# Feed-forward phase: when the vector engine forms each group's gated activation relative to the down-projection accumulation

A Trainium2 kernel in raw Bass, reviewed for correctness before it was run.

## The reference

~~~python
import jax, jax.numpy as jnp
from jax import lax
import numpy as np
D_MODEL = 1024
BATCH = 1
SEQ = 1024
DEPTH = 2
GRID_W = 64
CTX_LEN = 256
N_EVEN = (DEPTH + 1) // 2
N_ODD = DEPTH // 2
N_MOD = 6
EPS = 1e-6
POOL_WINDOWS = (2, 4, 8, 16)
N_POOL = 4
POOL_GROUP = 3 * D_MODEL // 16
POOL_WIDTH = N_POOL * POOL_GROUP
FOURIER_WIDTH = D_MODEL // 4
AB_WIDTH = POOL_WIDTH + FOURIER_WIDTH
HEAD_DIM = 64
N_Q_HEADS = D_MODEL // 128
N_KV_HEADS = N_Q_HEADS // 4
GQA_GROUP = N_Q_HEADS // N_KV_HEADS
WINDOW = 128
BLOCK = 128
ROPE_THETA = 10000.0
RWKV_HEADS = D_MODEL // 128
RWKV_WIDTH = RWKV_HEADS * HEAD_DIM
DECAY_LORA = 64
AAA_LORA = 64
GATE_LORA = 128
GN_EPS = 64e-5
ATT_WIDTH = N_Q_HEADS * HEAD_DIM
KV_WIDTH = N_KV_HEADS * HEAD_DIM
CD_SIZES = (ATT_WIDTH, KV_WIDTH, KV_WIDTH, 3 * RWKV_WIDTH, DECAY_LORA, AAA_LORA, GATE_LORA)
CD_WIDTH = 2560
CD_OUT = ATT_WIDTH + RWKV_WIDTH
D_FF = 2816
kernel_name = 'hybrid_pool_fourier_swa_rwkv7_dit'
def _rmsnorm(x, g):
    xf = x.astype(jnp.float32)
    y = xf * lax.rsqrt(jnp.mean(xf * xf, axis=-1, keepdims=True) + EPS)
    return (y * g.astype(jnp.float32)).astype(x.dtype)
def _modulate(x, shift, scale):
    return x * (1 + scale) + shift
def _dwconv3(x, w):
    xp = jnp.pad(x, ((0, 0), (1, 1), (0, 0)))
    return xp[:, :-2] * w[0] + xp[:, 1:-1] * w[1] + xp[:, 2:] * w[2]
def _split_sizes(t, sizes):
    out, start = [], 0
    for s in sizes:
        out.append(t[..., start:start + s])
        start += s
    return out
def _pool_minus_self(x, window):
    T = x.shape[1]
    left = window // 2
    right = window - 1 - left
    xf = x.astype(jnp.float32)
    cs = jnp.pad(jnp.cumsum(xf, axis=1), ((0, 0), (1, 0), (0, 0)))
    t = jnp.arange(T)
    lo = jnp.maximum(t - left, 0)
    hi = jnp.minimum(t + right + 1, T)
    mean = (cs[:, hi] - cs[:, lo]) / (hi - lo).astype(jnp.float32)[None, :, None]
    return (mean - xf).astype(x.dtype)
def _ab_mixer(u, w_in, pool_w, pool_scale, fourier_w, w_out):
    B, T, _ = u.shape
    z = u @ w_in
    za, zb = z[..., :POOL_WIDTH], z[..., POOL_WIDTH:]
    groups = jnp.split(za, N_POOL, axis=-1)
    pooled = jnp.stack([_pool_minus_self(g, w) for g, w in zip(groups, POOL_WINDOWS)], axis=2)
    ya = jnp.einsum('btgc,gcd->btgd', pooled, pool_w).reshape(B, T, POOL_WIDTH) * pool_scale
    spec = jnp.fft.fft2(zb.astype(jnp.float32), axes=(1, 2), norm='ortho').real
    yb = spec.astype(z.dtype) @ fourier_w
    return jnp.concatenate([ya, yb], axis=-1) @ w_out
def _axial_rope(x, pos_row, pos_col):
    half = HEAD_DIM // 2
    inv = ROPE_THETA ** (-jnp.arange(0, half, 2, dtype=jnp.float32) / half)
    xf = x.astype(jnp.float32)
    def rot(xs, pos):
        ang = pos.astype(jnp.float32)[:, None] * inv[None, :]
        cos = jnp.cos(ang)[None, :, None, :]
        sin = jnp.sin(ang)[None, :, None, :]
        x1, x2 = xs[..., :half // 2], xs[..., half // 2:]
        return jnp.concatenate([x1 * cos - x2 * sin, x2 * cos + x1 * sin], axis=-1)
    out = jnp.concatenate([rot(xf[..., :half], pos_row), rot(xf[..., half:], pos_col)], axis=-1)
    return out.astype(x.dtype)
def _sink_attend(q, ks, vs, masks, sink):
    B, Q, HK, G, _ = q.shape
    scale = HEAD_DIM ** -0.5
    logits = []
    for kt, m in zip(ks, masks):
        s = jnp.einsum('bqhgd,bkhd->bhgqk', q, kt).astype(jnp.float32) * scale
        if m is not None:
            s = jnp.where(m, s, -jnp.inf)
        logits.append(s)
    logits.append(jnp.broadcast_to(sink.reshape(HK, G, 1, 1).astype(jnp.float32), (B, HK, G, Q, 1)))
    p = jax.nn.softmax(jnp.concatenate(logits, axis=-1), axis=-1)
    outs, off = [], 0
    for vt in vs:
        K = vt.shape[1]
        outs.append(jnp.einsum('bhgqk,bkhd->bqhgd', p[..., off:off + K].astype(vt.dtype), vt))
        off += K
    out = outs[0]
    for o in outs[1:]:
        out = out + o
    return out
def _window_attention(q, k, v, kc, vc, sink):
    B, T = q.shape[:2]
    nb = T // BLOCK
    pad = ((0, 0), (BLOCK, BLOCK), (0, 0), (0, 0))
    kp, vp = jnp.pad(k, pad), jnp.pad(v, pad)
    qg = q.reshape(B, T, N_KV_HEADS, GQA_GROUP, HEAD_DIM)
    offs_q = jnp.arange(BLOCK)
    offs_k = jnp.arange(3 * BLOCK)
    def one_block(i):
        start = i * BLOCK
        q_i = lax.dynamic_slice_in_dim(qg, start, BLOCK, axis=1)
        k_i = lax.dynamic_slice_in_dim(kp, start, 3 * BLOCK, axis=1)
        v_i = lax.dynamic_slice_in_dim(vp, start, 3 * BLOCK, axis=1)
        qpos = start + offs_q
        kpos = start - BLOCK + offs_k
        m = (jnp.abs(kpos[None, :] - qpos[:, None]) <= WINDOW) & (kpos >= 0)[None, :] & (kpos < T)[None, :]
        return _sink_attend(q_i, [k_i, kc], [v_i, vc], [m, None], sink)
    o = lax.map(one_block, jnp.arange(nb))
    return jnp.moveaxis(o, 0, 1).reshape(B, T, ATT_WIDTH)
def _rwkv_prepare(rkv, wl, al, conv_w, w0, w2, a0, a2, k_k, k_a):
    B, T, _ = rkv.shape
    f32 = jnp.float32
    heads = lambda t: t.reshape(B, T, RWKV_HEADS, HEAD_DIM)
    r, k, v = jnp.split(_dwconv3(rkv, conv_w).astype(f32), 3, axis=-1)
    kk = heads(k * k_k)
    kk = kk * lax.rsqrt(jnp.sum(kk * kk, axis=-1, keepdims=True) + EPS)
    dirs = []
    for d in range(2):
        w_log = -jax.nn.softplus(-(w0[d] + jnp.tanh(wl.astype(f32)) @ w2[d])) - 0.5
        decay = jnp.exp(-jnp.exp(w_log))
        a = jax.nn.sigmoid(a0[d] + al.astype(f32) @ a2[d])
        kmod = k * (1 + (a - 1) * k_a)
        dirs.append((heads(decay), heads(a), heads(kmod)))
    return heads(r), heads(v), kk, dirs
def _rwkv_scan(S0, decay, kk, a, k, v, r, reverse):
    to_time = lambda t: None if t is None else jnp.moveaxis(t, 1, 0)
    def step(S, xs):
        w_t, kk_t, a_t, k_t, v_t, r_t = xs
        sa = jnp.einsum('bhvk,bhk->bhv', S, kk_t)
        S = S * w_t[:, :, None, :] - sa[..., None] * (kk_t * a_t)[:, :, None, :] + v_t[..., None] * k_t[:, :, None, :]
        y = None if r_t is None else jnp.einsum('bhvk,bhk->bhv', S, r_t)
        return S, y
    xs = tuple(to_time(t) for t in (decay, kk, a, k, v, r))
    S, ys = lax.scan(step, S0, xs, reverse=reverse)
    return S, (None if ys is None else jnp.moveaxis(ys, 0, 1))
def _rwkv_out(y, r, v, dirs, gl, r_k, lnx_w, lnx_b, g_up, dtype):
    B, T = y.shape[:2]
    mu = jnp.mean(y, axis=-1, keepdims=True)
    var = jnp.mean(jnp.square(y - mu), axis=-1, keepdims=True)
    yn = ((y - mu) * lax.rsqrt(var + GN_EPS)).reshape(B, T, RWKV_WIDTH) * lnx_w + lnx_b
    bonus = (jnp.sum(r * dirs[0][2] * r_k, axis=-1, keepdims=True)
             + jnp.sum(r * dirs[1][2] * r_k, axis=-1, keepdims=True)) * v
    gate = jax.nn.sigmoid(gl) @ g_up
    return ((yn + bonus.reshape(B, T, RWKV_WIDTH)) * gate).astype(dtype)
def _cd_mixer(u, uc, pos_row, pos_col, ctx_out, w_in, q_norm, k_norm, sink, conv_w,
              w0, w2, a0, a2, k_k, k_a, r_k, lnx_w, lnx_b, g_up, w_out):
    B, T, _ = u.shape
    C = uc.shape[1]
    q, k, v, rkv, wl, al, gl = _split_sizes(u @ w_in, CD_SIZES)
    q_c, k_c, v_c, rkv_c, wl_c, al_c, gl_c = _split_sizes(uc @ w_in, CD_SIZES)
    q = _axial_rope(_rmsnorm(q.reshape(B, T, N_Q_HEADS, HEAD_DIM), q_norm), pos_row, pos_col)
    k = _axial_rope(_rmsnorm(k.reshape(B, T, N_KV_HEADS, HEAD_DIM), k_norm), pos_row, pos_col)
    v = v.reshape(B, T, N_KV_HEADS, HEAD_DIM)
    k_c = _rmsnorm(k_c.reshape(B, C, N_KV_HEADS, HEAD_DIM), k_norm)
    v_c = v_c.reshape(B, C, N_KV_HEADS, HEAD_DIM)
    att = _window_attention(q, k, v, k_c, v_c, sink)
    rw = (conv_w, w0, w2, a0, a2, k_k, k_a)
    rr_c, rv_c, rkk_c, dirs_c = _rwkv_prepare(rkv_c, wl_c, al_c, *rw)
    rr, rv, rkk, dirs = _rwkv_prepare(rkv, wl, al, *rw)
    S0 = jnp.zeros((B, RWKV_HEADS, HEAD_DIM, HEAD_DIM), jnp.float32)
    ys, ys_c = [], []
    for d, rev in enumerate((False, True)):
        dec_c, a_c, km_c = dirs_c[d]
        S_ctx, yc_d = _rwkv_scan(S0, dec_c, rkk_c, a_c, km_c, rv_c, rr_c if ctx_out else None, rev)
        dec, a, km = dirs[d]
        _, y_d = _rwkv_scan(S_ctx, dec, rkk, a, km, rv, rr, rev)
        ys.append(y_d)
        ys_c.append(yc_d)
    mix = _rwkv_out(ys[0] + ys[1], rr, rv, dirs, gl, r_k, lnx_w, lnx_b, g_up, u.dtype)
    out = jnp.concatenate([att, mix], axis=-1) @ w_out
    if not ctx_out:
        return out, None
    q_c = _rmsnorm(q_c.reshape(B, C, N_KV_HEADS, GQA_GROUP, HEAD_DIM), q_norm)
    att_c = _sink_attend(q_c, [k_c], [v_c], [None], sink).reshape(B, C, ATT_WIDTH)
    mix_c = _rwkv_out(ys_c[0] + ys_c[1], rr_c, rv_c, dirs_c, gl_c, r_k, lnx_w, lnx_b, g_up, uc.dtype)
    out_c = jnp.concatenate([att_c, mix_c], axis=-1) @ w_out
    return out, out_c
def _conv_ffn(u, w_up, conv_w, w_down):
    gate, val = jnp.split(_dwconv3(u @ w_up, conv_w), 2, axis=-1)
    return (jax.nn.silu(gate) * val) @ w_down
def setup_inputs(seed: int = 0) -> dict:
    key = jax.random.key(seed)
    keys = iter(jax.random.split(key, 48))
    def nrm(shape, std):
        return jax.random.normal(next(keys), shape, jnp.float32) * std
    D = D_MODEL
    return {
        'x': nrm((BATCH, SEQ, D), 1.0),
        'c': nrm((BATCH, D), 1.0),
        'ctx': nrm((BATCH, CTX_LEN, D), 1.0),
        'c_ctx': nrm((D,), 1.0),
        'ada_w': nrm((DEPTH, D, N_MOD * D), 0.5 * D ** -0.5),
        'ada_b': nrm((DEPTH, N_MOD * D), 0.02),
        'norm1': 1.0 + nrm((DEPTH, D), 0.05),
        'norm2': 1.0 + nrm((DEPTH, D), 0.05),
        'ffn_up': nrm((DEPTH, D, 2 * D_FF), D ** -0.5),
        'ffn_conv': nrm((DEPTH, 3, 2 * D_FF), 3 ** -0.5),
        'ffn_down': nrm((DEPTH, D_FF, D), D_FF ** -0.5),
        'ab_w_in': nrm((N_EVEN, D, AB_WIDTH), D ** -0.5),
        'pool_w': nrm((N_EVEN, N_POOL, POOL_GROUP, POOL_GROUP), POOL_GROUP ** -0.5),
        'pool_scale': 1.0 + nrm((N_EVEN, POOL_WIDTH), 0.1),
        'fourier_w': nrm((N_EVEN, FOURIER_WIDTH, FOURIER_WIDTH), FOURIER_WIDTH ** -0.5),
        'ab_w_out': nrm((N_EVEN, AB_WIDTH, D), AB_WIDTH ** -0.5),
        'cd_w_in': nrm((N_ODD, D, CD_WIDTH), D ** -0.5),
        'q_norm': 1.0 + nrm((N_ODD, HEAD_DIM), 0.05),
        'k_norm': 1.0 + nrm((N_ODD, HEAD_DIM), 0.05),
        'attn_sink': nrm((N_ODD, N_Q_HEADS), 0.5),
        'rwkv_conv': nrm((N_ODD, 3, 3 * RWKV_WIDTH), 3 ** -0.5),
        'rwkv_w0': jax.random.uniform(next(keys), (N_ODD, 2, RWKV_WIDTH), jnp.float32, -6.0, 0.0),
        'rwkv_w2': nrm((N_ODD, 2, DECAY_LORA, RWKV_WIDTH), 0.5 * DECAY_LORA ** -0.5),
        'rwkv_a0': nrm((N_ODD, 2, RWKV_WIDTH), 0.5),
        'rwkv_a2': nrm((N_ODD, 2, AAA_LORA, RWKV_WIDTH), 0.5 * AAA_LORA ** -0.5),
        'rwkv_k_k': 0.85 + nrm((N_ODD, RWKV_WIDTH), 0.05),
        'rwkv_k_a': 1.0 + nrm((N_ODD, RWKV_WIDTH), 0.05),
        'rwkv_r_k': nrm((N_ODD, RWKV_HEADS, HEAD_DIM), 0.1),
        'rwkv_lnx_w': 1.0 + nrm((N_ODD, RWKV_WIDTH), 0.05),
        'rwkv_lnx_b': nrm((N_ODD, RWKV_WIDTH), 0.02),
        'rwkv_g_up': nrm((N_ODD, GATE_LORA, RWKV_WIDTH), GATE_LORA ** -0.5),
        'cd_w_out': nrm((N_ODD, CD_OUT, D), CD_OUT ** -0.5),
    }
def reference(x, c, ctx, c_ctx, ada_w, ada_b, norm1, norm2, ffn_up, ffn_conv, ffn_down,
              ab_w_in, pool_w, pool_scale, fourier_w, ab_w_out,
              cd_w_in, q_norm, k_norm, attn_sink, rwkv_conv, rwkv_w0, rwkv_w2, rwkv_a0, rwkv_a2,
              rwkv_k_k, rwkv_k_a, rwkv_r_k, rwkv_lnx_w, rwkv_lnx_b, rwkv_g_up, cd_w_out):
    L = x.shape[1]
    rows = L // GRID_W
    pos_row = jnp.repeat(jnp.arange(rows, dtype=jnp.int32), GRID_W)
    pos_col = jnp.broadcast_to(jnp.arange(GRID_W, dtype=jnp.int32)[None, :], (rows, GRID_W)).reshape(-1)
    h, hc = x, ctx
    for layer in range(DEPTH):
        last = layer == DEPTH - 1
        even = layer % 2 == 0
        j = layer // 2
        mod = jax.nn.silu(c) @ ada_w[layer] + ada_b[layer]
        sh1, sc1, gt1, sh2, sc2, gt2 = jnp.split(mod[:, None, :], N_MOD, axis=-1)
        u = _modulate(_rmsnorm(h, norm1[layer]), sh1, sc1)
        if (not last) or (not even):
            mod_c = jax.nn.silu(c_ctx) @ ada_w[layer] + ada_b[layer]
            csh1, csc1, cgt1, csh2, csc2, cgt2 = jnp.split(mod_c, N_MOD, axis=-1)
            uc = _modulate(_rmsnorm(hc, norm1[layer]), csh1, csc1)
        if even:
            ab = (ab_w_in[j], pool_w[j], pool_scale[j], fourier_w[j], ab_w_out[j])
            y = _ab_mixer(u, *ab)
            yc = None if last else _ab_mixer(uc, *ab)
        else:
            y, yc = _cd_mixer(u, uc, pos_row, pos_col, not last, cd_w_in[j], q_norm[j], k_norm[j],
                              attn_sink[j], rwkv_conv[j], rwkv_w0[j], rwkv_w2[j], rwkv_a0[j], rwkv_a2[j],
                              rwkv_k_k[j], rwkv_k_a[j], rwkv_r_k[j], rwkv_lnx_w[j], rwkv_lnx_b[j],
                              rwkv_g_up[j], cd_w_out[j])
        ffn = (ffn_up[layer], ffn_conv[layer], ffn_down[layer])
        h = h + gt1 * y
        h = h + gt2 * _conv_ffn(_modulate(_rmsnorm(h, norm2[layer]), sh2, sc2), *ffn)
        if not last:
            hc = hc + cgt1 * yc
            hc = hc + cgt2 * _conv_ffn(_modulate(_rmsnorm(hc, norm2[layer]), csh2, csc2), *ffn)
    return h
_drawn_inputs = setup_inputs
def setup_inputs(seed=0):
    import zlib
    import numpy as np
    out = dict(_drawn_inputs(seed))
    spreads = {}
    factors = {'norm1': 2.848,
     'q_norm': 173.114,
     'k_norm': 162.452,
     'attn_sink': 8.0,
     'rwkv_w2': 8.0,
     'rwkv_k_k': 200.0,
     'rwkv_k_a': 6.625,
     'rwkv_lnx_w': 64.0,
     'rwkv_lnx_b': 200.0}
    for name, (base, spread) in spreads.items():
        noise = np.random.default_rng([zlib.crc32(name.encode()), seed]).standard_normal(out[name].shape)
        drawn = base * np.exp(spread * noise) if base else spread * noise
        out[name] = __import__('jax').numpy.asarray(drawn.astype(out[name].dtype))
    for name, factor in factors.items():
        out[name] = (out[name] * factor).astype(out[name].dtype)
    return out
~~~

## The kernel before

This version passed the check below.

Parts that the change does not touch are left out, as marked.

~~~python
import numpy as np
import concourse.bass as bass
from concourse import mybir
ALU = mybir.AluOpType
ACT = mybir.ActivationFunctionType
AX = mybir.AxisListType
F32 = mybir.dt.float32
F32R = mybir.dt.float32r
P = 128
D = 1024
KT = D // P
SEQ = 1024
CTX = 256
NT = SEQ + CTX
COLS = [(0, 512), (512, 512), (1024, 256)]
SEGS = [(0, SEQ), (SEQ, CTX)]
FF = 2816
FT = FF // P
GROUPS = FT // 2
EPS = 1e-6
GRID_W = 64
ZT = 2560 // P
ZA_AT = [8, 8 + SEQ + 16]
PW = ZA_AT[1] + CTX + 8
def za_col(at):
    return at + (ZA_AT[0] if at < SEQ else ZA_AT[1] - SEQ)
class Chain:
    def __init__(self, eng, sem, base=0):
        self.eng, self.sem, self.n, self.base = eng, sem, 0, base
    def link(self, ins):
        ins.then_inc(self.sem, 1)
        self.n += 1
        self.eng.wait_ge(self.sem, self.n + self.base)
class Kernel:
    def __init__(self, nc, a, out):
# ... lines 36 to 48 left out
        self.s_at = self.top
        self.act_hi = place("act_hi", [P, 2, 2, NT], F32R)
        self.act_lo = place("act_lo", [P, 2, 2, NT], F32R)
        self.t_at = self.top
        self.top += 2 * NT * 4
# ... lines 54 to 62 left out
        self.ps = nc.psum_tensor("ps", [P, 2, 4, 512], F32).__enter__()
# ... lines 64 to 69 left out
    def sem(self, name):
        sem = self.nc.alloc_semaphore(name)
# ... lines 72 to 82 left out
_SMALL = [("cond", 16), ("ada_b", 96), ("norm", 32), ("conv", 2 * 3 * 44), ("pool_scale", 6),
# ... lines 84 to 88 left out
SMALL_N = _o
class Weights:
# ... lines 91 to 95 left out
    def load(self, sp):
        def pair(i, first):
            for s in range(2):
                if not first:
                    sp.wait_ge(self.split, 2 * i + s - 1)
                sp.dma_start(self.K.raw[:, s, :], self.dram[2 * i + s]).then_inc(self.loaded[s], 16)
# ... lines 102 to 104 left out
    def divide_one(self, pool, raw, slot, nth, turn):
        K = self.K
# ... lines 107 to 110 left out
        pool.tensor_tensor(K.wlo[:, slot, :], K.raw[:, raw, :], K.whi[:, slot, :],
                           ALU.subtract).then_inc(self.split, 1)
    def divide(self, pool, tile_done, norm=None):
        for n in range(self.nblk):
            if norm is not None and n <= 3:
                norm.pool(pool, n)
            if n >= 3:
                pool.wait_ge(tile_done, n - 2)
            self.divide_one(pool, n % 2, n % 3, n, n // 2)
def product(pe, K, slot, s, xhi, xlo, k, sub, cols, start, stop):
    mm = None
    w = slice(sub * P, (sub + 1) * P)
    for n, (wt, x) in enumerate([(K.whi, xhi), (K.whi, xlo), (K.wlo, xhi)]):
        for c, (at, width) in enumerate(cols):
            mm = pe.matmul(K.ps[:, slot, c, 0:width], wt[:, s, w], x[:, k, at:at + width],
                           start=start and n == 0, stop=stop and n == 2)
    return mm
def bank_cols(K, slot, cols=COLS):
    n = cols[-1][0] + cols[-1][1]
    return K.ps[:, slot, :, :].rearrange("p b c -> p (b c)")[:, 0:n]
def setup_phase(K):
    nc, a = K.nc, K.a
    RING = 4
# ... lines 134 to 136 left out
    NCH = 2 * 12
    h_in, small_in, ada_in = K.sem("h_in"), K.sem("small_in"), [K.sem(f"ada_in{s}") for s in range(RING)]
    consts, silu_done, rows_done = K.sem("consts"), K.sem("silu_done"), K.sem("ada_rows_done")
    row_out, turned, mod_done = K.sem("ada_row_out"), K.sem("ada_turned"), K.sem("mod_done")
    gains, eye0 = K.sem("gains"), K.sem("eye_zero")
    with nc.Block() as block:
# ... lines 143 to 164 left out
        def _(act):
            act.wait_ge(small_in, 16)
            act.activation(sc[:, :, :], K.S("cond").rearrange("p (k c) -> p k c", c=2),
                           ACT.Silu).then_inc(silu_done, 1)
            for n in range(NCH):
                act.wait_ge(rows_done, n + 1)
# ... lines 171 to 174 left out
        def _(pe):
            def turn(n):
# ... lines 177 to 183 left out
                mm.then_inc(turned, 1)
            pe.wait_ge(silu_done, 1)
            for n in range(NCH):
                pe.wait_ge(ada_in[n % RING], 16 * (n // RING + 1))
# ... lines 188 to 217 left out
class Norm:
    W = 256
    POOL_K = 2
    ACT_K = 3
    def __init__(self, K, n, n_tok=NT):
        self.K, self.n, self.chunks = K, n, n_tok // self.W
        tag, W = f"n{n}", self.W
        self.sq = K.place(f"{tag}_sq", [P, 2, KT, W], F32, at=K.s_at)
# ... lines 226 to 239 left out
    def act(self, act):
        K = self.K
# ... lines 242 to 269 left out
    def pe(self, pe):
        K = self.K
# ... lines 272 to 281 left out
        for c in range(self.chunks):
            if c and c + 1 < self.chunks:
                sums(c + 1)
            pe.wait_ge(self.inverted, c + 1)
# ... lines 286 to 296 left out
    def dve(self, dve):
# ... lines 298 to 304 left out
        for c in range(self.chunks + 1):
# ... lines 306 to 322 left out
            if c >= 1:
                m = c - 1
                dve.wait_ge(self.hi_done, m + 1)
                dve.tensor_tensor(K.ulo[:, 0:kd, self.cols(m)], self.u[:, m % 2, 0:kd, :],
                                  K.uhi[:, 0:kd, self.cols(m)], ALU.subtract).then_inc(self.lo_dve, 1)
                dve.wait_ge(self.lo_dve, m + 1)
    def pool(self, pool, block):
# ... lines 330 to 336 left out
        def lo(m):
            if m < self.chunks:
                pool.wait_ge(self.hi_done, m + 1)
                pool.tensor_tensor(K.ulo[:, kd:KT, self.cols(m)], self.u[:, m % 2, kd:KT, :],
                                   K.uhi[:, kd:KT, self.cols(m)], ALU.subtract).then_inc(self.lo_pool, 1)
        order = [[(pair, 0), (pair, 1)], [(pair, 2), (pair, 3), (lo, 0)], [(pair, 4), (lo, 1), (lo, 2)],
                 [(lo, 3), (lo, 4)]]
# ... lines 344 to 350 left out
def out_phase(K, tag, dram, layer, cols, segs, y_dram=None):
    nc = K.nc
    W = Weights(K, tag, dram, KT)
    done, added = K.sem(f"{tag}_tile_done"), K.sem(f"{tag}_added")
    if y_dram is not None:
        y = K.place(f"{tag}_y", [P, KT, SEQ], F32, at=K.s_at)
        y_in = [K.sem(f"{tag}_y_in{k}") for k in range(KT)]
        y_hi, y_split = K.sem(f"{tag}_y_hi"), K.sem(f"{tag}_y_split")
    with nc.Block() as block:
        @block.scalar
        def _(act):
            if y_dram is not None:
                for k in range(KT):
                    act.dma_start(y[:, k, :], y_dram[k]).then_inc(y_in[k], 16)
# ... lines 365 to 371 left out
        def _(pe):
            for m in range(KT):
# ... lines 374 to 376 left out
                for k in range(KT):
                    if y_dram is not None and m == 0:
                        pe.wait_ge(y_split, k + 1)
                    mm = product(pe, K, m % 2, m % 3, K.uhi, K.ulo, k, k, cols, k == 0, k == KT - 1)
                mm.then_inc(done, 1)
        @block.vector
        def _(dve):
            if y_dram is not None:
                for k in range(KT):
                    dve.wait_ge(y_in[k], 16)
                    dve.tensor_copy(K.uhi[:, k, 0:SEQ], y[:, k, :]).then_inc(y_hi, 1)
                    dve.wait_ge(y_hi, k + 1)
                    dve.tensor_tensor(K.ulo[:, k, 0:SEQ], y[:, k, :], K.uhi[:, k, 0:SEQ],
                                      ALU.subtract).then_inc(y_split, 1)
            for m in range(KT):
                dve.wait_ge(done, m + 1)
                add_gated(dve, K, layer, 2, m, m % 2, segs).then_inc(added, 1)
def conv_taps(dve, K, chain, cv, psum, w0, w2, segs):
    for at, n in segs:
        chain.link(dve.scalar_tensor_tensor(cv[:, at + 1:at + n], psum[:, at:at + n - 1], w0,
                                            cv[:, at + 1:at + n], ALU.mult, ALU.add))
        last = dve.scalar_tensor_tensor(cv[:, at:at + n - 1], psum[:, at + 1:at + n], w2,
                                        cv[:, at:at + n - 1], ALU.mult, ALU.add)
        if at + n != segs[-1][0] + segs[-1][1]:
            chain.link(last)
    return last
def ffn_phase(K, layer, cols, segs, out=None):
    nc = K.nc
    tag = f"ffn{layer}"
    n_tok = cols[-1][0] + cols[-1][1]
    G = GROUPS
    W = Weights(K, tag, K.a["ffn"][layer], 6 * G)
    norm = Norm(K, 2 * layer + 1, n_tok)
    cv = K.place(f"{tag}_cv", [P, 2, NT], F32, at=K.t_at)
    up_done, down_done, added = [K.sem(f"{tag}_{x}") for x in ("up_done", "down_done", "added")]
    centre, conv_done, silu_done, act_ready = [K.sem(f"{tag}_{x}") for x in
                                               ("centre", "conv_done", "silu_done", "act_ready")]
    dve_own, stored = K.sem(f"{tag}_dve_own"), K.sem(f"{tag}_stored")
    tap0 = SMALL["conv"][0] + layer * 3 * 44
    def tap(t, g, q):
        at = tap0 + t * 44 + (q % 2) * FT + q // 2 + 2 * g
        return K.small[:, bass.ds(at, 1)]
    def schedule(up, down, engine):
# ... lines 420 to 429 left out
        down(G - 1, 0)
    def is_early(g):
        return isinstance(g, int) and g < 2
    def is_last(g):
        return isinstance(g, int) and g == G - 1
    def before_up(g):
        return 4 * g if is_early(g) else 6 * g - 2
    def before_down(g):
        return 6 * g + (4 if is_last(g) else 8)
    with nc.Block() as block:
        @block.sync
        def _(sp):
            W.load(sp)
            if out is not None:
                for m in range(KT):
                    sp.wait_ge(added, 8 * (G - 1) + m + 1)
                    sp.dma_start(out[m], K.h[:, m, 0:n_tok]).then_inc(stored, 16)
                sp.wait_ge(stored, 16 * KT)
        @block.gpsimd
        def _(pool):
            def up(g, par):
                if is_early(g):
                    free = [[None, None, None, (up_done, 1)],
                            [(up_done, 4), (up_done, 2), (up_done, 3), (up_done, 5)]][g]
                else:
                    free = [(up_done, 4 * g), (down_done, 8 * (g - 1)), (down_done, 8 * (g - 1)),
                            (up_done, 4 * g + 1)]
                for q in range(4):
                    if is_early(g) and g == 0:
                        norm.pool(pool, q)
                    if free[q] is not None:
                        pool.wait_ge(*free[q])
                    turn = (2 * g if is_early(g) else 3 * g - 1) + q // 2
                    W.divide_one(pool, q % 2, q % 3, before_up(g) + q, turn)
            def down(g, par):
                for b in range(2):
                    if is_last(g):
                        pool.wait_ge(down_done, 8 * g)
                    else:
                        pool.wait_ge(up_done, 4 * (g + 1) + 2 + b)
                    W.divide_one(pool, b, 1 + b, before_down(g) + b, 3 * g + (2 if is_last(g) else 4))
            schedule(up, down, pool)
        @block.tensor
        def _(pe):
            def up(g, par):
                for q in range(4):
                    if not (is_early(g) and g == 0 and q < 2):
                        pe.wait_ge(conv_done, 4 * g + q - 1)
                    if not is_early(g) and q < 2:
                        pe.wait_ge(added, 8 * (g - 1) - 1 + q)
                    pe.wait_ge(W.split, before_up(g) + q + 1)
                    for k in range(KT):
                        mm = product(pe, K, q % 2, q % 3, K.uhi, K.ulo, k, k, cols, k == 0, k == KT - 1)
                    mm.then_inc(up_done, 1)
            def down(g, par):
                pe.wait_ge(W.split, before_down(g) + 2)
                pe.wait_ge(act_ready, 2 * g + 2)
                for m in range(KT):
                    if m < 2 and not is_last(g):
                        pe.wait_ge(conv_done, 4 * (g + 1) + 3 + m)
                    if m >= 2 or is_last(g):
                        pe.wait_ge(added, 8 * g + m - 1)
                    for f in range(2):
                        mm = product(pe, K, m % 2, 1 + f, K.act_hi[:, par], K.act_lo[:, par], f, m,
                                     cols, f == 0, f == 1)
                    mm.then_inc(down_done, 1)
            norm.pe(pe)
            schedule(up, down, pe)
        @block.scalar
        def _(act):
            def up(g, par):
                for q in range(4):
                    x = q % 2
                    act.wait_ge(up_done, 4 * g + q + 1)
                    if not (is_early(g) and g == 0 and q < 2):
                        act.wait_ge(act_ready, 2 * g + q // 2)
                    act.activation(cv[:, x, 0:n_tok], bank_cols(K, q % 2, cols), ACT.Identity,
                                   scale=tap(1, g, q)).then_inc(centre, 1)
                    if x == 0:
                        act.wait_ge(conv_done, 4 * g + q + 1)
                        act.activation(cv[:, 0, 0:n_tok], cv[:, 0, 0:n_tok], ACT.Silu).then_inc(silu_done, 1)
            norm.act(act)
            schedule(up, lambda g, par: None, act)
        @block.vector
        def _(dve):
            per_conv = 2 * len(segs) - 1
            per_group = 2 * (2 * per_conv + 2)
            def up(g, par):
                own = Chain(dve, dve_own, per_group * g)
                for q in range(4):
                    x = q % 2
                    dve.wait_ge(centre, 4 * g + q + 1)
                    conv_taps(dve, K, own, cv[:, x, :], bank_cols(K, q % 2, cols), tap(0, g, q),
                              tap(2, g, q), segs).then_inc(conv_done, 1)
                    if x == 1:
                        f = q // 2
                        dve.wait_ge(conv_done, 4 * g + q + 1)
                        dve.wait_ge(silu_done, 2 * g + f + 1)
                        own.link(dve.tensor_tensor(cv[:, 1, 0:n_tok], cv[:, 1, 0:n_tok], cv[:, 0, 0:n_tok],
                                                   ALU.mult))
                        if not is_early(g) and f == 0:
                            dve.wait_ge(down_done, 8 * (g - 1))
                        own.link(dve.tensor_copy(K.act_hi[:, par, f, 0:n_tok], cv[:, 1, 0:n_tok]))
                        dve.tensor_tensor(K.act_lo[:, par, f, 0:n_tok], cv[:, 1, 0:n_tok],
                                          K.act_hi[:, par, f, 0:n_tok], ALU.subtract).then_inc(act_ready, 1)
                assert own.n == per_group
            def down(g, par):
                for m in range(KT):
                    dve.wait_ge(down_done, 8 * g + m + 1)
                    add_gated(dve, K, layer, 5, m, m % 2, segs).then_inc(added, 1)
            norm.dve(dve)
            schedule(up, down, dve)
def ab_in_phase(K):
    nc = K.nc
    K.za = K.place("za", [P, 6, PW], F32, at=K.s_at)
    K.zb = K.place("zb", [P, 2, NT], F32, at=K.s_at + 4 * 6 * PW)
    W = Weights(K, "abin", K.a["ab_in"], KT)
    norm = Norm(K, 0)
    done, stored, zeroed = K.sem("abin_done"), K.sem("abin_stored"), K.sem("abin_zeroed")
    with nc.Block() as block:
        @block.sync
        def _(sp):
            W.load(sp)
        @block.gpsimd
        def _(pool):
            W.divide(pool, done, norm)
        @block.tensor
        def _(pe):
            norm.pe(pe)
            for m in range(KT):
                pe.wait_ge(W.split, m + 1)
                if m >= 2:
                    pe.wait_ge(stored, m - 1)
                for k in range(KT):
                    mm = product(pe, K, m % 2, m % 3, K.uhi, K.ulo, k, k, COLS, k == 0, k == KT - 1)
                mm.then_inc(done, 1)
        @block.vector
        def _(dve):
            norm.dve(dve)
            dve.wait_ge(norm.lo_dve, norm.chunks)
            dve.wait_ge(norm.lo_pool, norm.chunks)
            dve.memset(K.za[:, :, :], 0.0).then_inc(zeroed, 1)
        @block.scalar
        def _(act):
            norm.act(act)
            act.wait_ge(zeroed, 1)
            for m in range(KT):
                act.wait_ge(done, m + 1)
                z = bank_cols(K, m % 2)
                if m < 6:
                    act.copy(K.za[:, m, ZA_AT[0]:ZA_AT[0] + SEQ], z[:, 0:SEQ])
                    act.copy(K.za[:, m, ZA_AT[1]:ZA_AT[1] + CTX], z[:, SEQ:NT]).then_inc(stored, 1)
                else:
                    act.copy(K.zb[:, m - 6, :], z).then_inc(stored, 1)
def pool_fourier_phase(K):
    nc, a = K.nc, K.a
    za, zb = K.za, K.zb
    PQ = K.place("dft_pq", [P, NT // P, 512], F32, at=K.u_at)
    mats = K.place("dft_mats", [P, 3, 2, 256], F32, at=K.u_at + 20480)
    G = K.place("dft_g", [P, 2, 512], F32, at=K.u_at + 26624)
    tab = K.place("dft_tab", [P, 2, 2, SEQ], F32, at=K.u_at + 40960)
    ctab = K.place("dft_ctab", [P, 2, 2, CTX], F32, at=K.u_at + 57344)
    pmat = K.place("pool_mats", [P, 14, P], F32, at=K.w_at)
    win = K.place("pool_win", [P, 2, PW], F32, at=K.w_at + 7168)
    yt = K.place("mix_y", [P, NT], F32, at=K.w_at + 7168 + 8 * PW)
    mats_in, ctab_in, pmat_in = K.sem("dft_mats_in"), K.sem("dft_ctab_in"), K.sem("pool_mats_in")
    tab_in = [K.sem("dft_tab_in0"), K.sem("dft_tab_in1")]
    g_done, g_out, pq_done, pq_out, tab_used = [K.sem(f"dft_{x}") for x in ("g", "g_out", "pq", "pq_out", "tab_used")]
    yb_done, dve_own, pooled, ya_done, y_out, y_hi, y_split = [
        K.sem(f"mix_{x}") for x in ("yb", "dve_own", "pooled", "ya", "y_out", "y_hi", "y_split")]
    TT = SEQ // P
    pieces = [(0, 0, 128, 2), (1, 0, 64, 2), (1, 64, 128, 4), (2, 0, 128, 4),
              (3, 0, 128, 8), (4, 0, 64, 8), (4, 64, 128, 16), (5, 0, 128, 16)]
    outs = [(0, [0, 1]), (1, [0, 1, 2]), (2, [1, 2])]
    order = [6, 7] + list(range(6))
    with nc.Block() as block:
        @block.sync
        def _(sp):
            sp.dma_start(mats[:, :, :, :], a["dft_ch"]).then_inc(mats_in, 16)
            for t in range(2):
                sp.dma_start(tab[:, t, :, :], a["dft_tok"][t]).then_inc(tab_in[t], 16)
# ... lines 611 to 616 left out
        def _(pe):
# ... lines 618 to 632 left out
            for t in range(TT):
                pe.wait_ge(pq_out, t + 1)
                pe.wait_ge(tab_in[t % 2], 16 * (t // 2 + 1))
                for s in range(2):
                    for m in range(2):
                        for c in range(2):
                            mm = pe.matmul(K.ps[:, 0, 2 * m + c, :], PQ[:, t, s * 256 + m * P:s * 256 + (m + 1) * P],
                                           tab[:, t % 2, s, c * 512:(c + 1) * 512], start=t == 0 and s == 0,
                                           stop=t == TT - 1 and s == 1)
                mm.then_inc(tab_used, 1)
            pe.wait_ge(ctab_in, 16)
            pe.wait_ge(pq_out, NT // P)
            for m in range(2):
                for t in range(2):
                    for s in range(2):
                        mm = pe.matmul(K.ps[:, 1, m, 0:CTX], PQ[:, TT + t, s * 256 + m * P:s * 256 + (m + 1) * P],
                                       ctab[:, t, s, :], start=t == 0 and s == 0, stop=t == 1 and s == 1)
            mm.then_inc(yb_done, 1)
            pe.wait_ge(pmat_in, 16)
# ... lines 652 to 685 left out
        def _(dve):
            own = Chain(dve, dve_own)
            edge = K.S("edge").rearrange("p (w s e) -> p w s e", w=4, s=2)
            for t, p0, p1, w in pieces:
# ... lines 690 to 692 left out
                while s < w:
                    n -= s
                    nxt = win[p0:p1, b, :]
                    own.link(dve.tensor_tensor(nxt[:, 0:n], cur[:, 0:n], cur[:, s:s + n], ALU.add))
                    cur, s, b = nxt, 2 * s, 1 - b
                wi = w.bit_length() - 2
                for seg, at in enumerate(ZA_AT):
                    size = SEGS[seg][1]
                    first = at - w // 2
                    ends = cur[:, first:first + size].rearrange("p (s e) -> p s e", e=8)[:, ::size // 8 - 1, :]
                    own.link(dve.tensor_tensor(ends, ends, edge[p0:p1, wi, :, :], ALU.mult))
                for seg, at in enumerate(ZA_AT):
                    size = SEGS[seg][1]
                    first = at - w // 2
                    own.link(dve.scalar_tensor_tensor(za[p0:p1, t, at:at + size], cur[:, first:first + size], 1.0 / w,
                                                      za[p0:p1, t, at:at + size], ALU.mult, ALU.subtract))
            dve.sem_inc(pooled, 1)
            for n, m in enumerate(order):
                dve.wait_ge(y_out, n + 1)
                dve.tensor_copy(K.uhi[:, m, :], yt[:, :]).then_inc(y_hi, 1)
                dve.wait_ge(y_hi, n + 1)
                dve.tensor_tensor(K.ulo[:, m, :], yt[:, :], K.uhi[:, m, :], ALU.subtract).then_inc(y_split, 1)
def cd_in_phase(K):
    nc = K.nc
    st = K.place("cd_stage", [P, 3, NT], F32, at=K.s_at)
    W = Weights(K, "cdin", K.a["cd_in"], ZT)
    norm = Norm(K, 2)
    done, centre, ready = K.sem("cdin_done"), K.sem("cdin_centre"), K.sem("cdin_ready")
    dve_own = K.sem("cdin_dve_own")
    out = [K.sem(f"cdin_out{s}") for s in range(3)]
    rc = K.S("rconv")
    def conv(m):
        return 6 <= m < 18
    def m_cols(m):
        return COLS[:2] if m < 4 or m == 19 else COLS
    with nc.Block() as block:
        @block.sync
# ... lines 730 to 771 left out
        def _(dve):
            norm.dve(dve)
            own = Chain(dve, dve_own)
            for m in range(6, 18):
                dve.wait_ge(centre, m - 5)
                conv_taps(dve, K, own, st[:, m % 3, :], bank_cols(K, m % 2), rc[:, m - 6:m - 5],
                          rc[:, 24 + m - 6:25 + m - 6], SEGS).then_inc(ready, 1)
def attention_phase(K, g):
    nc, a = K.nc, K.a
    NB = SEQ // P
    at = [K.u_at]
    def buf(name, shape, dt=F32):
        t = K.place("att_" + name, shape, dt, at=at[0])
        at[0] += -(-4 * int(np.prod(shape[1:])) // 32) * 32
        assert at[0] <= K.s_end
        return t
    X = buf("x", [P, 3, NT])
# ... lines 789 to 816 left out
    S = lambda n: K.sem("att_" + n)
    sq_done, summed, root_done, rms_done, rms_spread, normed, turned, cos_done, roped, dve_own = [
        S(x) for x in ("sq", "sum", "root", "rms", "rms_spread", "normed", "turned", "cos", "roped",
                       "dve_own")]
    k_in, aux_in, tab_in, v_in, sink_in = [S(x) for x in ("k_in", "aux_in", "tab_in", "v_in", "sink_in")]
    q_in, hi3_done, kc_hi = [S("q_in0"), S("q_in1")], S("hi3"), S("kc_hi")
# ... lines 823 to 828 left out
    NCK = len(chunks)
    ROT = NCK - 1
# ... lines 831 to 841 left out
    with nc.Block() as block:
# ... lines 843 to 857 left out
        def _(pool):
# ... lines 859 to 874 left out
            pool.tensor_tensor(kk[64:128, 0:SEQ], X[64:128, 2, 0:SEQ], kk[64:128, 0:SEQ],
                               ALU.subtract).then_inc(lo_pool, 1)
            pool.wait_ge(hi_done, 5)
            for h in range(2):
                q = slice(64 * h, 64 * h + 64)
                pool.wait_ge(lo_pool, h + 1)
                pool.tensor_tensor(ql[0:64, :, h, :], X[q, 0, 0:SEQ].rearrange("p (b c) -> p b c", c=P),
                                   qh[q, :, h, :], ALU.subtract).then_inc(lo_pool, 1)
        @block.tensor
        def _(pe):
# ... lines 885 to 922 left out
            def scores(n):
                i, h = n // 4, n % 4
                ks = keys(i)
                W = P * len(ks)
# ... lines 927 to 939 left out
            def keyed_scores(i, j):
# ... lines 941 to 946 left out
                pe.matmul(o, kk[:, t * P:(t + 1) * P], ql[:, i, :, :], start=False, stop=False)
                if t < 8 and t != i:
                    pe.matmul(o, band[:, (t - i + 1) * P:(t - i + 2) * P],
                              eye[:, :].rearrange("p (o c) -> p o c", o=1).to_broadcast([P, 4, P]),
# ... lines 951 to 982 left out
            for i in range(NB):
# ... lines 984 to 989 left out
                for j in range(5):
                    if j < 4 and i + 1 < NB:
                        scores(4 * (i + 1) + j)
                    if j < len(tiles(i)):
# ... lines 994 to 1006 left out
        def _(act):
# ... lines 1008 to 1036 left out
            for i in range(NB):
# ... lines 1038 to 1041 left out
                for j in range(len(tiles(i))):
                    n = first[i] + j
                    act.wait_ge(keyed, n + 1)
                    if j == 0 and i >= 2:
                        act.wait_ge(pv_done, i - 1)
                    act.activation(pT[:, i % 2, j, :, :].rearrange("p h c -> p (h c)"), sT_ps(n),
                                   ACT.Exp).then_inc(exp_done, 1)
                    if j == 1 and i >= 2:
                        out(i - 2)
            out(NB - 2)
            out(NB - 1)
        @block.vector
        def _(dve):
            own = Chain(dve, dve_own)
            dve.wait_ge(aux_in, 16)
            dve.tensor_copy(eye[:, :], K.eye[:, :]).then_inc(consts, 1)
# ... lines 1058 to 1075 left out
            for j in range(ROT):
# ... lines 1077 to 1083 left out
                dve.wait_ge(turned, j + 1)
                own.link(dve.tensor_tensor(t1[:, j % 2, 1, 0:w], K.ps[:, 0, 2 + j % 2, 0:w], tab[:, 1, c:c + w],
                                           ALU.mult))
                dve.wait_ge(cos_done, j + 1)
# ... lines 1088 to 1093 left out
            for h in (1, 0):
# ... lines 1095 to 1099 left out
                dve.tensor_tensor(ql[0:64, :, 2 + h, :], X[q, 1, 0:SEQ].rearrange("p (b c) -> p b c", c=P),
                                  qh[q, :, 2 + h, :], ALU.subtract).then_inc(lo_dve, 1)
            dve.wait_ge(kc_hi, 1)
            dve.tensor_tensor(kk[64:128, SEQ:NT], X[64:128, 2, SEQ:NT], kk[64:128, SEQ:NT],
                              ALU.subtract).then_inc(lo_dve, 1)
            def maxima(i):
                for h in range(4):
# ... lines 1107 to 1111 left out
                s = i % 2
                own.link(dve.tensor_tensor(top[:, s, :], mx[:, s, :], sink[:, :], ALU.max))
                if i >= 2:
                    dve.wait_ge(es_done, i - 1)
                    dve.wait_ge(neg_turned, i - 1)
                dve.tensor_tensor(ds[:, s, :], sink[:, :], top[:, s, :], ALU.subtract)
                own.link(dve.tensor_scalar(nhi[:, s, :], top[:, s, :], -1.0, None, ALU.mult))
                dve.tensor_copy(neg[:, s, 0:4], nhi[:, s, :])
                dve.scalar_tensor_tensor(neg[:, s, 4:8], top[:, s, :], -1.0, nhi[:, s, :], ALU.mult,
                                         ALU.subtract).then_inc(neg_done, 1)
            def spread(i):
                dve.wait_ge(neg_turned, i + 1)
# ... lines 1124 to 1129 left out
            def scale_out(i):
                dve.wait_ge(pv_done, i + 1)
                dve.wait_ge(es_done, i + 1)
                own.link(dve.tensor_tensor(den[:, :], pv_ps[:, :, 64], es[:, i % 2, :], ALU.add))
                own.link(dve.reciprocal(rd[:, :], den[:, :]))
                if i >= 2:
                    dve.wait_ge(y_turned, i - 1)
# ... lines 1137 to 1150 left out
CL = 64
NC = NT // CL
NL = SEQ // CL
TOK = NT // P
DECAY = float(np.exp(-0.5))
UNITS = [(d, hp) for d in range(2) for hp in range(2)]
class Rwkv:
    def __init__(self, K):
# ... lines 1159 to 1161 left out
        def keep(name, shape):
            t = K.place("rw_" + name, shape, F32, at=self.at)
            self.at += -(-4 * int(np.prod(shape[1:])) // 32) * 32
            assert self.at <= K.s_end
            return t
        def low(name, shape):
            t = K.place("rw_" + name, shape, F32, at=self.low)
            self.low += -(-4 * int(np.prod(shape[1:])) // 32) * 32
            assert self.low <= K.u_at
            return t
        self.ar = keep("ar", [P, 2, TOK, 2, P])
# ... lines 1173 to 1187 left out
def rwkv_prepare(K, p):
    nc, a = K.nc, K.a
    R = Rwkv(K)
    K.R = R
    t0 = R.temp_at
    def temp(i, name):
        assert t0 + 4 * NT * (i + 1) <= K.s_end, name
        return K.place("rwp_" + name, [P, NT], F32, at=t0 + 4 * NT * i)
    k, kk, wa = [temp(i, n) for i, n in enumerate(("k", "kk", "wa"))]
# ... lines 1197 to 1220 left out
    with nc.Block() as block:
# ... lines 1222 to 1299 left out
        def _(dve):
            own = Chain(dve, d_own)
            dve.wait_ge(k_in, 48)
            own.link(dve.tensor_scalar(kk[:, :], k[:, :], k_k, None, ALU.mult))
            dve.tensor_tensor(kk2[:, :], kk[:, :], kk[:, :], ALU.mult).then_inc(kk2_done, 1)
            def running(d):
                dve.wait_ge(sg_done, d + 1)
                own.link(dve.tensor_tensor_scan(cc[d][:, :], one[:, :], sg[d][:, :], 0.0, ALU.mult, ALU.add))
                own.link(dve.tensor_copy(R.pend[:, d, :], chunked(cc[d][:, :])[:, :, CL - 1]))
                if d == 0:
                    dve.tensor_tensor(cx[d][:, :], cc[d][:, :], sg[d][:, :], ALU.subtract).then_inc(c_done, 1)
                else:
                    tot = R.pend[:, d, :].rearrange("p (c o) -> p c o", o=1).to_broadcast([P, NC, CL])
                    own.link(dve.tensor_tensor(chunked(cx[d][:, :]), tot, chunked(cc[d][:, :]), ALU.subtract))
                    dve.tensor_tensor(cc[d][:, :], cx[d][:, :], sg[d][:, :], ALU.add).then_inc(c_done, 1)
            def kmod(d):
                dve.wait_ge(a_done, d + 1)
                own.link(dve.tensor_scalar(km[d][:, :], av[d][:, :], -1.0, k_a, ALU.add, ALU.mult))
                dve.scalar_tensor_tensor(km[d][:, :], km[d][:, :], 1.0, k[:, :], ALU.add,
                                         ALU.mult).then_inc(km_done, 1)
# ... lines 1320 to 1356 left out
def rwkv_chunks(K, p):
    nc = K.nc
    R = K.R
    t0 = [R.temp_at]
    def temp(name, shape):
        n = -(-4 * int(np.prod(shape[1:])) // 32) * 32
        t = K.place("rwc_" + name, shape, F32, at=t0[0])
        t0[0] += n
        assert t0[0] <= K.s_end, (name, t0[0] - K.s_end)
        return t
    TM = temp("tm", [P, 2, 5, P])
    AZ = temp("az", [P, 2, 4, P])
    SB = temp("sb", [P, 2, 2, 2, 2, P])
    SK = temp("sk", [P, 2, 2, 2, 2, P])
    M = temp("m", [P, 2, 4, P])
    X = temp("x", [P, 2, 4, 2, P])
    PX = temp("px", [P, 2, 4, P])
    TW = temp("tw", [P, 2, 4, P])
# ... lines 1375 to 1378 left out
    LV = 5
    LEVEL0, TW_STAGE = 3, 3 + 3 * LV - 1
    OUT_STAGE = TW_STAGE + 1
    STAGES = OUT_STAGE + 1
# ... lines 1383 to 1450 left out
    def act_stage(act, n, t, s):
# ... lines 1452 to 1458 left out
        if n == TW_STAGE:
            return act.copy(TW[:, s, :, :], ps[:, 3, :].rearrange("p (u c) -> p u c", u=4))
        if n == OUT_STAGE and t < SEQ // P:
            return act.copy(R.Y[:, t * P:(t + 1) * P], ps[:, 3, 0:P])
        return None
    def dve_stage(dve, own, n, t, s):
# ... lines 1465 to 1471 left out
        if n == 2:
            own.link(dve.tensor_tensor(by_unit(M[:, s]), ps[:, 0:2, 0:256].rearrange("p h (d c) -> p d h c", d=2),
                                       over_heads(flip_d(R.mask[:, :, 0, :])), ALU.mult))
            sb = SB[:, s, :, :, 0, :].rearrange("p h d c -> p d h c")
            own.link(dve.tensor_tensor(by_unit(X[:, s, :, 1, :]), sb, over_heads(R.level[:, 0, :, :]), ALU.mult))
            own.link(dve.tensor_tensor(by_unit(X[:, s, :, 0, :]), by_unit(M[:, s]),
                                       over_heads(flip_d(R.level[:, 0, :, :])), ALU.mult))
            return dve.tensor_tensor(X[:, s].rearrange("p u m c -> p (u m) c"),
# ... lines 1480 to 1502 left out
        return None
    on_act = lambda n, t: n in (0, 2, TW_STAGE) or (n == OUT_STAGE and t < SEQ // P)
    on_dve = lambda n, t: n in (1, 2, OUT_STAGE) or LEVEL0 <= n < TW_STAGE
    groups, n = [], 0
    while n < STAGES:
        size = 2 if LEVEL0 <= n < TW_STAGE - 1 and (n - LEVEL0) % 3 == 1 else 1
        groups.append(range(n, n + size))
        n += size
# ... lines 1511 to 1516 left out
    def runs_ahead(n):
        return LEVEL0 < n < TW_STAGE and (n - LEVEL0) % 3 in (0, 2)
    with nc.Block() as block:
        @block.tensor
# ... lines 1521 to 1536 left out
        def _(dve):
            own = Chain(dve, d_own)
            for n, t, s in steps:
                if on_dve(n, t):
# ... lines 1541 to 1545 left out
def rwkv_scan(K, p):
    nc = K.nc
    R = K.R
    at = [R.temp_at]
    def temp(name, shape):
        t = K.place("rws_" + name, shape, F32, at=at[0])
        at[0] += -(-4 * int(np.prod(shape[1:])) // 32) * 32
        assert at[0] <= K.s_end
        return t
    S = temp("s", [P, 2, NC, CL])
# ... lines 1556 to 1562 left out
    (y_done, added, mean_done, centred, sq_done, var_done, root, inverted, fac_done, spread, own_s, fin, stored,
     eps_set) = [K.sem(f"rws_{n}") for n in ("y", "added", "mean", "centred", "sq", "var", "root", "inverted", "fac",
                                            "spread", "dve_own", "fin", "stored", "eps")]
    half = lambda i: slice(512 * i, 512 * (i + 1))
    with nc.Block() as block:
# ... lines 1568 to 1610 left out
        def _(dve):
            own = Chain(dve, own_s)
            for d in range(2):
                dve.tensor_copy(S[:, d, 1, :], R.HP[:, d, order[d][0], :]).then_inc(moved[d], 1)
# ... lines 1615 to 1621 left out
            for i in range(2):
                own.link(dve.tensor_tensor(R.Y[:, half(i)], R.Y[:, half(i)], K.ps[:, 1, i, :], ALU.add))
                dve.tensor_tensor(R.Y[:, half(i)], R.Y[:, half(i)], K.ps[:, 1, 2 + i, :], ALU.add).then_inc(added, 1)
            dve.wait_ge(added, 2)
# ... lines 1626 to 1637 left out
            for i in range(2):
                y = R.Y[:, half(i)]
                dve.wait_ge(spread, i + 1)
                own.link(dve.scalar_tensor_tensor(y, y, R.vec[:, 7:8], K.ps[:, 1, 2 + i, :], ALU.mult, ALU.mult))
                own.link(dve.scalar_tensor_tensor(y, y, R.vec[:, 8:9], R.bonus[:, half(i)], ALU.add, ALU.add))
                dve.tensor_tensor(y, y, R.gate[:, half(i)], ALU.mult).then_inc(fin, 1)
        @block.scalar
# ... lines 1645 to 1669 left out
LAT_COLS, LAT_SEGS = COLS[:2], SEGS[:1]
def build(nc, a, out):
    K = Kernel(nc, a, out)
    K.z = nc.dram_tensor("z_scratch", (ZT, P, NT), F32, kind="Internal").ap()
    K.y = nc.dram_tensor("y_scratch", (KT, P, SEQ), F32, kind="Internal").ap()
# ... lines 1675 to 1690 left out
    for f in phases[:STOP]:
        f()
        if K.sems:
            K.phase_over()
    if STOP is not None:
        store_phase(K)
def rwkv_phases(K, per):
# ... lines 1698 to 1766 left out
OUT_COLS = SEQ
STOP = None
# ... lines 1769 to 1812 left out
def kernel(**inputs):
# ... lines 1814 to 1817 left out
    a = {n: nc.dram_tensor(f"in_{n}", v.shape, F32, kind="ExternalInput").ap() for n, v in arrays.items()}
    out = nc.dram_tensor("out", (KT, P, OUT_COLS), F32, kind="ExternalOutput").ap()
# ... lines 1820 to 1823 left out
~~~

## The change

The vector engine used to form silu(gate) * value and its high/low split for both halves of a group inside `up`. The change moves that work into a helper, `activation`. From group 1 on, the second half is deferred into the previous group's `down`, after the first two output tiles have been added to `h`. The PSUM slots that the tensor engine is waiting for are then drained sooner, and the activation work overlaps the matmuls of tiles 2 and 3.

~~~diff
--- before.py
+++ after.py
@@ -513,31 +513,33 @@
         @block.vector
         def _(dve):
             per_conv = 2 * len(segs) - 1
             per_group = 2 * (2 * per_conv + 2)
+            def activation(own, g, par, f):
+                dve.wait_ge(conv_done, 4 * g + 2 * f + 2)
+                dve.wait_ge(silu_done, 2 * g + f + 1)
+                own.link(dve.tensor_tensor(cv[:, 1, 0:n_tok], cv[:, 1, 0:n_tok], cv[:, 0, 0:n_tok], ALU.mult))
+                if not is_early(g) and f == 0:
+                    dve.wait_ge(down_done, 8 * (g - 1))
+                own.link(dve.tensor_copy(K.act_hi[:, par, f, 0:n_tok], cv[:, 1, 0:n_tok]))
+                dve.tensor_tensor(K.act_lo[:, par, f, 0:n_tok], cv[:, 1, 0:n_tok],
+                                  K.act_hi[:, par, f, 0:n_tok], ALU.subtract).then_inc(act_ready, 1)
             def up(g, par):
                 own = Chain(dve, dve_own, per_group * g)
                 for q in range(4):
                     x = q % 2
                     dve.wait_ge(centre, 4 * g + q + 1)
                     conv_taps(dve, K, own, cv[:, x, :], bank_cols(K, q % 2, cols), tap(0, g, q),
                               tap(2, g, q), segs).then_inc(conv_done, 1)
-                    if x == 1:
-                        f = q // 2
-                        dve.wait_ge(conv_done, 4 * g + q + 1)
-                        dve.wait_ge(silu_done, 2 * g + f + 1)
-                        own.link(dve.tensor_tensor(cv[:, 1, 0:n_tok], cv[:, 1, 0:n_tok], cv[:, 0, 0:n_tok],
-                                                   ALU.mult))
-                        if not is_early(g) and f == 0:
-                            dve.wait_ge(down_done, 8 * (g - 1))
-                        own.link(dve.tensor_copy(K.act_hi[:, par, f, 0:n_tok], cv[:, 1, 0:n_tok]))
-                        dve.tensor_tensor(K.act_lo[:, par, f, 0:n_tok], cv[:, 1, 0:n_tok],
-                                          K.act_hi[:, par, f, 0:n_tok], ALU.subtract).then_inc(act_ready, 1)
-                assert own.n == per_group
+                    if q == 1 or (q == 3 and is_early(g) and g == 0):
+                        activation(own, g, par, q // 2)
             def down(g, par):
                 for m in range(KT):
                     dve.wait_ge(down_done, 8 * g + m + 1)
                     add_gated(dve, K, layer, 5, m, m % 2, segs).then_inc(added, 1)
+                    if m == 1 and not is_last(g):
+                        own = Chain(dve, dve_own, per_group * (g + 1) + per_group - 2)
+                        activation(own, g + 1, 1 - par, 1)
             norm.dve(dve)
             schedule(up, down, dve)
 def ab_in_phase(K):
     nc = K.nc
~~~

## The check

The check is the build for the chip, then a run in the instruction-level simulator with its race detector on. The run must end, and the outputs must be finite and agree with the reference within bounds. The ways it can end:

A. it passes
B. a data race: two accesses to the same memory (SBUF, PSUM or DRAM) that nothing orders, a PSUM bank conflict among them
C. a semaphore race: a wait that different increments can meet, or an increment or clear that is not ordered with a wait and can change what the wait sees
D. deadlock or hang: instructions wait on each other for ever, whether the build finds the cycle, the simulator stops, or the run times out
E. NaN or inf turns up in an output or on the way
F. wrong values: finite, but they differ from the reference by more than the check allows
G. a read of memory that was never written or still holds another tile's data, or an access out of bounds
H. the build refuses the kernel: no space, an operand or instruction that the hardware rules do not allow, or a check of the builder such as low-precision accumulation
I. the chip stops the program with an error

## The review, before the run

**Trip order.** The body of `schedule` is not shown, but `before_up` and `before_down` fix it. The blocks are up0 0–3, up1 4–7, down0 8–9, up2 10–13, down1 14–15, and so on to up10 58–61, down9 62–63, down10 64–65. That is 66 = 6·11, so the order is up0, up1, down0, up2, down1, …, up10, down9, down10.

**Coverage.** Group 0 does both halves in `up`. Group g+1 (1 to 10) does half 0 in `up(g+1)` and half 1 in `down(g)`, which follows directly. `down(10)` is excluded by `not is_last(g)`. Each half runs exactly once, and `act_ready` still counts in the order 2g+f+1.

**`dve_own`, the place that deserves least trust.** With two segments `per_conv` is 3 and `per_group` is 16.
- `up(0)` makes 4·3+2+2 = 16 links.
- `up(1)` starts at base 16 and makes 14, reaching 30.
- `down(0)` starts at 16·1+16−2 = 30 and makes 2, reaching 32, which is the base of `up(2)`.
- With one segment `per_group` is 8. `up(1)` goes from 8 to 14, and `down(0)` from 14 to 16.

The removed assertion no longer held for groups that defer, and the bases still agree. They are linear in `g`, as the existing waits are.

**`cv` held longer.** Half 1 of group g+1 now stays in `cv` until tile 1 of `down(g)` has been added. The next writer is ScalarE in `up(g+2)`, behind `act.wait_ge(act_ready, 2 * g + q // 2)`. For q = 0 that is 2(g+2), which is the increment after the deferred subtract. Both `cv` halves are therefore free before reuse. For `up(1)` the value is 2, which group 0 still provides inside `up(0)`.

**`act_hi` and `act_lo`.** The deferred write goes to parity `1 - par`, half 1, while TensorE reads parity `par` in `down(g)`. The earlier reader of that parity is `down(g-1)`. Half 0 of group g+1 already waited `down_done >= 8*g` on this engine. For group 1 it is a first use.

**TensorE's use.** `down(g)` waits `act_ready >= 2*g+2`. For g ≥ 1 that increment comes in VectorE's `down(g-1)`, before `up(g+1)`. For g = 0 it comes in `up(0)`. `down(10)` needs 22, supplied in `down(9)`.

**Deadlock.** After tile 1, VectorE waits `conv_done >= 4(g+1)+4`, its own earlier increment, and `silu_done >= 2(g+1)+2`. That Silu belongs to q = 2 of `up(g+1)`. It needs `up_done`, half 0's `act_ready` and conv 2, all issued earlier. None depends on a later tile of `down(g)`.

TensorE meanwhile needs `added` 8g+1 and 8g+2 for tiles 2 and 3, both posted before the activation starts. ScalarE in `up(g+2)` needs the deferred `act_ready`, which VectorE posts before it enters `up(g+2)`.

**PSUM.** Tiles 0 and 1 of `down(g)` still wait for convs 2 and 3 through `4 * (g + 1) + 3 + m`. A conv follows ScalarE's `centre` read, so both readers have left the slot. The helper touches no PSUM.

**Same-engine hazards.** The Trainium skill's "VectorE: DVE Perf Modes" says that program order alone does not make a VectorE read-after-write safe. The helper waits `4 * g + 2 * f + 2` on `conv_done`, which equals the old `4 * g + q + 1` for q = 1 and 3. It links the product and the copy before the subtract. `add_gated` is not shown, but its arguments name the PSUM slot and tile and nothing in `cv`.

**Other checks.**
- The pool's weight slots wait on `up_done` and `down_done` only, and are unchanged.
- Shapes, dtypes and arithmetic are the same operations in another place, so numerics do not change.
- With a non-integer `g`, `is_early(g) and g == 0` stops at the `isinstance` test.
- `1 - par` needs a build-time parity, which the existing `K.act_hi[:, par]` indexing and `down(G - 1, 0)` suggest.

The remaining doubt is the unseen `schedule` and loop lowering.

Chances: A 93%, B 2%, C 1%, D 2%, E 0.3%, F 0.7%, G 0.3%, H 0.5%, I 0.2%.
Forecast: A

## The result

The version passed the check.

## Which parts matter

Each of these was run through the same check:

- the change without its part at lines 524 to 535 (from `if x == 1:`) of the kernel before: failed with a data race ("RaceCondition: Single-core race (core 0) / READ(ffn0_cv_2819) without proper synchronization with prior op WRITE(ffn0_cv_2819) which is DVE instruction #271, but this READ is only synchronized with DVE instructions through #265. / Prior Instruction I-5931 : DVE TensorTensor wait:S[ffn0_silu_done]>=4 out=[dt.float32@ffn0_cv_2819_set+1280:[[2560, 128], [1, 1280]]] in=[dt.float32@ffn0_cv_2819_set+1280:[[2560, 128], [1, 1280]], dt.float32@ffn0_cv_2819_set:[[2560, 128], [1, 1280]]] op=AluOpType.mult  update:S[ffn0_dve_own]++1")
- the change without its part at lines 540 to 540 (from `norm.dve(dve)`) of the kernel before: deadlocked ("DeadlockException: Deadlock detected! / simulate(): machine quiescent with 5 timeline(s) still parked — deadlock: /   core 0 I-15973: parked on SemWait { wait: SyncWait { sync_type: semaphore, id: 103, ant_name: Some("ffn0_w_split"), wait_mode: sem_ge_reg, wait_value: None, wait_reg: Some("SP_tmp_2830") }, receive_overhead_ns: 0 }")

## Why

The order of trips follows from the block numbers: `before_up` and `before_down` give up0, up1, down0, up2, down1, and so on to up10, down9, down10. Every group's second half is formed once: group 0's in `up(0)`, and group g+1's in `down(g)` for g from 0 to 9.

**VectorE's own semaphore.** `Chain.link` waits for `self.n + self.base`, so the base must equal the increments already posted.
- Layer 0 has two segments, so `per_conv` is 3 and `per_group` is 16.
- `up(0)` posts 16. `up(1)` now posts 12 tap links and 2 activation links, reaching 30. The base in `down(0)`, `per_group * (g + 1) + per_group - 2`, is 30, and two links reach 32, the base of `up(2)`.
- With one segment the same counts are 8, 14 and 16.

The run that kept the old block in `up` shows what a base that is too low does.
- `up(1)` then posts all 16 links and reaches 32, but the deferred chain still starts at 30.
- Its multiply is followed by a wait for 31, which is already met, so nothing holds back the copy that reads `cv`.
- The tool names a `TensorTensor` with `wait:S[ffn0_silu_done]>=4`, which is 2·1+1+1, group 1 half 1. It says the read is synchronized only through #265 while the write is #271.
- If `add_gated`, which is not printed, issues one instruction per segment, #265 is the copy in `up(1)` and #271 the deferred multiply.

A base that is too high would leave VectorE waiting for its own count. That was not run.

**The longer hold on `cv`.** ScalarE overwrites `cv` in `up(g+2)` only after `act.wait_ge(act_ready, 2 * g + q // 2)`. In `up(2)` at q = 0 that is 4, the deferred subtract of group 1. VectorE posts it in `down(0)`, before it enters `up(2)`.

The run without the part at `norm.dve(dve)`, the deferred call inserted just ahead of that line, shows this dependence.
- `act_ready` stops at 3: two from group 0, one from group 1 half 0. ScalarE parks in `up(2)` at q = 0 for 4. The deferred call that would post it is gone, and the next `act_ready` increment in the code, group 2 half 0, lies behind this same wait.
- VectorE, in `up(2)` at q = 0, waits for `centre` 9.
- TensorE issues q = 0 and q = 1 of `up(2)` and parks at q = 2 for `conv_done` 9.
- Pool finishes block 14 and waits in `down(1)` for `up_done` 11, so `split` stands at 15.
- By `2 * i + s - 1`, sync waits for 16 before it loads block 17. That is the `ffn0_w_split` wait the tool prints, and it makes five parked timelines. It is the last effect, not the cause.

**No cycle in the full change.** After tile 1 of `down(g)`, the deferred half needs group g+1's last convolution, which VectorE itself issued earlier, and `silu_done` 2(g+1)+2, from q = 2 of `up(g+1)`. Neither depends on a later tile. Tiles 2 and 3 need `added` 8g+1 and 8g+2, posted before the helper starts.

**`act_hi` and `act_lo`.** For g ≥ 1 the deferred half writes parity `1 - par`, last read in `down(g-1)`; for g = 0 it is a first use. VectorE has already waited for `down_done` 8g+2, which implies that reader is finished.

The evidence does not settle whether m == 1 is the only tile at which the call could stand, nor whether the change saves time. Neither was run.

## On a chip

A simulator pass says nothing of the time gained on a chip; nothing shown measures it. The Trainium skill's page "VectorE: DVE Perf Modes" states that on trn2 consecutive VectorE instructions without a wait can read stale data, so the helper's multiply, copy and subtract depend there on the `own.link` waits, which the code keeps.

## The review in hindsight

The forecast of a pass was right. Two steps decided it: the `dve_own` count (16, 30, 32, and 8, 14, 16 for one segment), and tying ScalarE's `act_ready` wait in `up(g+2)` to the deferred subtract in `down(g)`. Both left-out runs failed at exactly these places. Keeping the old block made the deferred base two too low and brought a race, and dropping the deferred call starved `act_ready` and stopped all five timelines.

The review named the `dve_own` bases as the place of least trust, and the race run bears that out. It did not say what a wrong base would do in each direction; adding that a low base gives an early wait, and so a race rather than a hang, would have made the check more useful. Of its remaining doubt, the order in `schedule` was already closed by the block numbers it counted, and the pass agrees; the loop lowering is not printed, and only the pass speaks for it.

## What to carry to other kernels

When work moves from one loop body to a later one, recount every cumulative semaphore whose base is computed from the trip number: a base that is too low lets a wait pass on older increments, and a same-engine read behind that wait can then race. Check also which later wait needs the moved increment, and that nothing on the path to posting it depends on an engine parked for it. In a deadlock report, look past the printed wait for the increment that is missing, since the engine named may stand at the end of the line.
